# A change to a kernel

A Trainium2 kernel in raw Bass. Each change is traced through the code before it is run; then its result is given, and at the end why.

## The inputs

From the reference program:

~~~python
D_MODEL = 1024
BATCH = 1
SEQ = 256
DEPTH = 2
DEC_BATCH = 8
DEC_SEQ = 4
PAST_LEN = 256
PAGE_SIZE = 128
N_HEADS = 8
HEAD_DIM = D_MODEL // N_HEADS
IDX_HEADS = 8
IDX_DIM = 64
IDX_TOPK = 256
IDX_QBLOCK = 64
ATTN_SCALE = HEAD_DIM ** -0.5
ATTN_SPLITS = (N_HEADS * HEAD_DIM,
               2 * N_HEADS * HEAD_DIM,
               3 * N_HEADS * HEAD_DIM,
               3 * N_HEADS * HEAD_DIM + IDX_HEADS * IDX_DIM,
               3 * N_HEADS * HEAD_DIM + IDX_HEADS * IDX_DIM + IDX_DIM)
ATTN_IN = 3 * N_HEADS * HEAD_DIM + IDX_HEADS * IDX_DIM + IDX_DIM + IDX_HEADS
GM_CHUNK = 128
GM_WIDTH = D_MODEL
GM_GROUPS = 8
GM_GROUP_DIM = GM_WIDTH // GM_GROUPS
D_FF = 2816
N_EXPERTS = 8
TOP_K_EXPERTS = 2
D_FF_EXPERT = 3584
N_ATTN_LAYERS = (DEPTH + 1) // 2
N_GMLP_LAYERS = DEPTH // 2
EPS = 1e-6
NEG = -1e30
kernel_name = 'dsa_gmlp_hybrid_step'
~~~

The reference program's inputs, by name, type and shape:

~~~text
x_prompt: float32 [1, 256, 1024]
x_sample: float32 [8, 4, 1024]
cache_k: float32 [1, 20, 128, 8, 128]
cache_v: float32 [1, 20, 128, 8, 128]
cache_kidx: float32 [1, 20, 128, 64]
page_table: int32 [8, 2]
norm_mix: float32 [2, 1024]
norm_ffn: float32 [2, 1024]
attn_w_in: float32 [1, 1024, 3656]
attn_g_q: float32 [1, 128]
attn_g_k: float32 [1, 128]
attn_g_kidx: float32 [1, 64]
attn_w_out: float32 [1, 1024, 1024]
gm_w_in: float32 [1, 1024, 2048]
gm_ln_g: float32 [1, 1024]
gm_ln_b: float32 [1, 1024]
gm_w_s: float32 [1, 8, 128, 128]
gm_b_s: float32 [1, 8, 128]
gm_w_out: float32 [1, 1024, 1024]
ffn_w_gate: float32 [1, 1024, 2816]
ffn_w_up: float32 [1, 1024, 2816]
ffn_w_down: float32 [1, 2816, 1024]
moe_w_router: float32 [1, 1024, 8]
moe_w_gate: float32 [1, 8, 1024, 3584]
moe_w_up: float32 [1, 8, 1024, 3584]
moe_w_down: float32 [1, 8, 3584, 1024]
~~~

## The kernel

This version passes the check below. Parts that the changes do not touch are left out, as marked.

~~~python
import itertools
from contextlib import ExitStack
import concourse.bass as bass
from concourse import mybir
from concourse.alu_op_type import AluOpType as ALU
F32 = mybir.dt.float32
F32R = mybir.dt.float32r
I32 = mybir.dt.int32
ACT = mybir.ActivationFunctionType
AX = mybir.AxisListType
P = 128
D = 1024
KD = D // P
NP = 256
NSEQ, TS = 8, 4
NS = NSEQ * TS
T = NP + NS
ROWS = [P, P, NS]
H, HD = 8, 128
IH, ID = 8, 64
PAST = 256
PAGES = PAST // P
WS = PAST + TS
# ... lines 24 to 32 left out
NEG = -1e30
MARK = -3e38
MARKED = -2e38
SCALE = HD ** -0.5
MAXBLK = (T + P - 1) // P
# ... lines 38 to 43 stand in the diff
WD = 3
OW = 3
GATE, UP, DOWN = range(3)
HALF = SLOT // 2
BODY = []
# ... lines 49 to 61 left out
    def add(self, name, consumer):
        self.index[name] = len(self.order)
        self.order.append(consumer)
    def ap(self, name):
        return self.banks[self.index[name] % len(self.banks)]
    def full(self, name):
        return self.full_sem, self.index[name] + 1
    def freed(self, name):
        n = self.index[name]
        who = self.order[n]
        return self.freed_sem[who], self.order[:n + 1].count(who)
    def free_sem(self, name):
        return self.freed_sem[self.order[self.index[name]]]
    def room(self, engine, name):
        n = self.index[name] - len(self.banks)
        if n >= 0:
            who = self.order[n]
            engine.wait_ge(self.freed_sem[who], self.order[:n + 1].count(who))
def build(nc, a, out):
    ctx = ExitStack()
    def sem(name):
        return ctx.enter_context(nc.semaphore(name))
    def sb(name, shape, dt=F32, stack=None):
        return (stack or ctx).enter_context(nc.sbuf_tensor(name, shape, dt))
    def both(name, shape, stack=None):
        with ExitStack() as under:
            bits12 = sb(name + "_r", shape, F32R, stack=under)
        return sb(name, shape, stack=stack), bits12
    rings = [both(f"ring{i}", [P, SLOT]) for i in range(RING - 1)]
    idx = ExitStack()
    qiz = sb("qiz", [P, IH, T], stack=idx)
    qix = sb("qix", [P, NSEQ, IH, TS], stack=idx)
    kisq = sb("kisq", [P, T], stack=idx)
    rls = sb("rls", [P, 2, WS], stack=idx)
    selm4 = sb("selm4", [P, 2, NS, IH], stack=idx)
    idx.close()
    assert IH * T + NSEQ * NS + T + 2 * WS + 2 * NS * IH <= SLOT
# ... lines 99 to 105 stand in the diff
    upper = sb("upper", [P, P])
    iota = sb("iota", [P, P])
    epst = sb("epst", [P, 1])
    sum4 = sb("sum4", [P, NS])
    trunk = ExitStack()
    xT = sb("xT", [P, KD, T], stack=trunk)
    hT, hT_r = both("hT", [P, KD, T], trunk)
# ... lines 113 to 117 left out
    early = ExitStack()
    hE, hE_r = both("hE", [P, KD, T], early)
# ... lines 120 to 132 left out
    selw = sb("selw", [P, 2, NS], stack=early)
    kiT = sb("kiT", [P, T], stack=early)
    kitok = sb("kitok", [P, 3, ID], stack=early)
    sc0 = sb("sc0", [P, P], stack=early)
    sc1 = sb("sc1", [P, NP], stack=early)
    scs = sb("scs", [NS, WS], stack=early)
# ... lines 139 to 143 left out
    rl = big[:].rearrange("p (g c) -> p g c", g=6)
# ... lines 145 to 155 left out
    under = ExitStack()
# ... lines 157 to 160 left out
    sq2 = sb("sq2", [P, 2, T], stack=early)
    rt2 = sb("rt2", [P, 2, T], stack=early)
    qkv = ExitStack()
    wde = sb("wde", [P, WRING, 1024], F32R, stack=qkv)
    qkv.close()
    KT = sb("KT", [P, 2, H, P], stack=early)
    sm = sb("sm", [P, 2, CH], stack=early)
    st = sb("st", [P, 4, 8], stack=early)
    PT = sb("PT", [P, 2, CH], stack=early)
# ... lines 170 to 175 stand in the diff
    kip = sb("kip", [P, NSEQ * PAGES, 2, ID], stack=early)
    early.close()
    dense = ExitStack()
    wd = sb("wd", [P, WD, 1024], F32R, stack=dense)
    hL, hL_r = both("hL", [P, KD, T], dense)
    ffn = ExitStack()
    hh = sb("hh", [P, NFB, T], F32R, stack=ffn)
    hhl, hhl_r = both("hhl", [P, NFB, T], ffn)
# ... lines 184 to 266 left out
    a_full, a_act, a_dve = sem("a_full"), sem("a_act"), sem("a_dve")
    b_full, b_act, b_dve = sem("b_full"), sem("b_act"), sem("b_dve")
    A = Bank(banks[0:6], a_full, {"act": a_act, "dve": a_dve})
    B = Bank(banks[6:8], b_full, {"act": b_act, "dve": b_dve})
    w_in = [sem(f"w_in{i}") for i in range(RING)]
    x_in = [sem(f"x_in{i}") for i in range(3)]
    par_in, pt_in, kip_in, gm_in, wr_in, ws_in = (sem(n) for n in
        ("par_in", "pt_in", "kip_in", "gm_in", "wr_in", "ws_in"))
    const, zeros, chain, achain, pchain = (sem(n) for n in ("const", "zeros", "chain", "achain", "pchain"))
    sq_act, sq_dve, root, h_ready = (sem(n) for n in ("sq_act", "sq_dve", "root", "h_ready"))
# ... lines 277 to 282 stand in the diff
    v_head, v_tail, v_used, o_used = (sem(n) for n in ("v_head", "v_tail", "v_used", "o_used"))
    pair_ok, stat_zero, stat_head = (sem(n) for n in ("pair_ok", "stat_zero", "stat_head"))
    qz_ok = sem("qz_ok")
    stored, kv_stored = sem("stored"), sem("kv_stored")
    ln_ok, lnroot, ws_ok, wsS_ok = (sem(n) for n in ("ln_ok", "lnroot", "ws_ok", "wsS_ok"))
    mk_ok, mix_ok, ln_bad = (sem(n) for n in ("mk_ok", "mix_ok", "ln_bad"))
    moe_zero, neg_m1, ex_ok, sel_ok, items_ok = (sem(n) for n in ("moe_zero", "neg_m1", "ex_ok", "sel_ok", "items_ok"))
    d_head, d_tail, p_tail, d_used = (sem(n) for n in ("d_head", "d_tail", "p_tail", "d_used"))
    h_head, h_tail, hh_head, hh_tail = (sem(n) for n in ("h_head", "h_tail", "hh_head", "hh_tail"))
    q_head, q_tail, q_used = sem("q_head"), sem("q_tail"), sem("q_used")
    usq_ok, usum_ok, r_ok, rk_ok, silu_ok, prod_ok, gelu_ok = (sem(n) for n in
        ("usq_ok", "usum_ok", "r_ok", "rk_ok", "silu_ok", "prod_ok", "gelu_ok"))
    o_head, o_tail, wo_head, wo_tail, wo_used = (sem(n) for n in
        ("o_head", "o_tail", "wo_head", "wo_tail", "wo_used"))
    late_ok, cnt_ok, dup_ok, many = sem("late_ok"), sem("cnt_ok"), sem("dup_ok"), sem("many")
    second_hi = sem("second_hi")
    y_half = sem("y_half")
    hs_ok, gvo_ok, bs_ok = sem("hs_ok"), sem("gvo_ok"), sem("bs_ok")
    ss_zero, ss_ok, ssum_ok, rroot, uT_ok, wrg_ok = (sem(n) for n in
        ("ss_zero", "ss_ok", "ssum_ok", "rroot", "uT_ok", "wrg_ok"))
    t_full, pg_full, ga_full, sc_full = (sem(n) for n in ("t_full", "pg_full", "ga_full", "sc_full"))
    comb_ok, table_set, table_in, from_in, to_in, y_out = (sem(n) for n in
        ("comb_ok", "table_set", "table_in", "from_in", "to_in", "y_out"))
    x_set, z_set, xg_in, z_in, xtok_in = (sem(n) for n in ("x_set", "z_set", "xg_in", "z_in", "xtok_in"))
    end_stored = sem("end_stored")
    gathers, scatters, looks = sem("gathers"), sem("scatters"), sem("looks")
    heTh_ok, xgh_ok, hoh_ok, yh_ok = (sem(n) for n in ("heTh_ok", "xgh_ok", "hoh_ok", "yh_ok"))
    sg_ok, he_ok, heT_ok, xg_ok, pickT_ok, y_ok, pick_ok, sc_ok = (sem(n) for n in
        ("sg_ok", "he_ok", "heT_ok", "xg_ok", "pickT_ok", "y_ok", "pick_ok", "sc_ok"))
    SCORES = {3 + g: g for g in range(6)}
# ... lines 313 to 322 left out
    B.add("ki", "dve")
    B.add("kissq", "act")
    for q in range(4):
        A.add(("kipt", q), "act")
# ... lines 327 to 347 stand in the diff
    for m in range(3):
        for half in range(2):
            A.add(("kt", m, half), ("act", "dve")[half])
    for g in range(2):
# ... lines 352 to 435 left out
        last = min(4 * i + 3, NFB - 1)
# ... lines 437 to 452 left out
    for n, (name, _) in enumerate(stream):
# ... lines 454 to 462 left out
    F0 = len(quarters)
# ... lines 464 to 474 left out
    for n, (tile, _, _) in enumerate(quarters):
        first_of.setdefault(tile, n)
    VQ0 = first_of["v", 0]
    FD0, GU0, GV0, GU4, GO0 = (first_of[t] for t in (("fd", 0, 0), ("gu", 0), ("gv", 0), ("gu", 1), ("go", 0)))
    def in_tile(n, ring=ring):
        tile, kind, q = quarters[n]
        if kind == "rows":
# ... lines 482 to 488 left out
    def its_tails_ready(n):
        return (p_tail, n + 1) if n < F0 else (d_tail, n - F0 + 1)
    def its_heads(n):
        buf = wde[:, n % WRING, :] if n < F0 else wd[:, (n - F0) % WD, :]
# ... lines 493 to 498 stand in the diff
        place = KT[:].rearrange("p a h s -> p (a h s)") if b % 2 == 0 else \
            hE[:].rearrange("p k t -> p (k t)")[:, 0:PAGES * H * P]
        return place.rearrange("p (h g s) -> p h g s", h=H, g=PAGES)
    def of_pair(g, pg, e, part, bank=None):
        if bank is not None:
# ... lines 504 to 553 left out
    def _(sp):
        sp.dma_start(pt_i[0:1, :], a["page_table"].rearrange("(o b) n -> o (b n)", o=1)).then_inc(pt_in, 16)
        for m in range(1, 3):
            src = x_prompt[P * m:P * m + P, :] if m < 2 else x_sample
            sp.dma_start(xin[0:ROWS[m], m, :], src).then_inc(x_in[m], 16)
        for n, (name, _) in enumerate(stream):
            if held_before(n) is not None:
                sp.wait_ge(*stream[held_before(n)][1])
            if n == 1:
                sp.wait_ge(par_in, 16 * 8)
            if n == 3:
                sp.wait_ge(pt_in, 16)
                for j in range(NSEQ * PAGES):
                    pg = sp.value_load(pt_i[0:1, j:j + 1], min_val=0, max_val=n_pool - 1)
# ... lines 568 to 576 stand in the diff
                        sp.wait_ge(*A.freed((group, 2, half)))
                    for m in range(3):
                        sp.dma_start(rows_of(pair, m), rows[0:ROWS[m], m, :]).then_inc(kv_stored, 16)
            s, got = stream_slot(n), w_in[stream_slot(n)]
            if name == "qi":
                sp.dma_start(tile_cols(s, CH), cols(w_att, QI0, CH)).then_inc(got, 16)
            elif name == "kiwi":
                t = tile_cols(s, SMALLW)
                sp.dma_start(t[:, :, 0:ID], cols(w_att, KI0, ID)).then_inc(got, 16)
                sp.dma_start(t[:, :, ID:2 * ID], cols(w_att, KI0, ID)).then_inc(got, 16)
                sp.dma_start(t[:, :, 2 * ID:SMALLW], cols(w_att, WI0, IH)).then_inc(got, 16)
            elif name[0] in ("q", "k", "v"):
                c0 = {"q": Q0, "k": K0, "v": V0}[name[0]] + CH * name[1]
                sp.dma_start(tile_cols(s, CH), cols(w_att, c0, CH)).then_inc(got, 16)
            elif name[0] in ("kp", "vp"):
                for j in range(2 * PAGES):
                    pg = sp.value_load(pt_i[0:1, 4 * name[1] + j:4 * name[1] + j + 1], min_val=0, max_val=n_pool - 1)
                    src = cache[name[0]][bass.ds(pg, 1), :, :].rearrange("o s c -> (o s) c")
                    sp.dma_start(ring[s][:, D * j:D * j + D], src).then_inc(got, 16)
            elif name[0] == "wo":
                sp.dma_start(tile_cols(s, CH), cols(w_o, CH * name[1], CH)).then_inc(got, 16)
            elif name[0] in ("fg", "fu"):
                w = w_fg if name[0] == "fg" else w_fu
                width = min(CH, DFF - CH * name[1])
                sp.dma_start(tile_cols(s, width), cols(w, CH * name[1], width)).then_inc(got, 16)
            elif name[0] == "fd":
                _, half, part = name
# ... lines 604 to 607 left out
            elif name[0] in ("gv", "gu"):
                c0 = (D if name[0] == "gv" else 0) + CH * name[1]
                sp.dma_start(tile_cols(s, CH), cols(w_gi, c0, CH)).then_inc(got, 16)
            elif name[0] == "go":
                sp.dma_start(tile_cols(s, CH), cols(w_go, CH * name[1], CH)).then_inc(got, 16)
        def expert_tile(e, g, kind, c):
            s, got = expert_slot(g), w_in[expert_slot(g)]
            if kind != DOWN:
                w = a["moe_w_gate" if kind == GATE else "moe_w_up"][0]
                src = w[bass.ds(e, 1), :, CH * c:CH * c + CH].rearrange("o (k p) f -> p (o k) f", p=P)
                sp.dma_start(tile_cols(s, CH), src).then_inc(got, 16)
# ... lines 619 to 623 left out
        for g, (kind, c) in enumerate(PRO + BODY):
            if g < RING:
                sp.wait_ge(*stream[N0 + g - RING][1])
            else:
                sp.wait_ge(q_tail, U0 + 2 * (g - RING + 1))
            expert_tile(c // NCH, g, kind, c % NCH)
        sp.wait_ge(items_ok, 1)
        last_item = sp.value_load(cnt_i[0:1, 0:1], min_val=E - 1, max_val=ITEMS - 1)
        def expert_body(i, tiles):
            for t, (kind, c) in enumerate(tiles):
                g = len(PRO) + t
                sp.wait_ge(q_tail, i * HI + (U0 + 2 * (g - RING + 1)))
# ... lines 636 to 639 left out
        sp.wait_ge(sc_ok, 5)
        sp.dma_start(o_y[1][:, 0:CH], xtok[0:NS, 2, 0:CH]).then_inc(end_stored, 16)
        sp.wait_ge(end_stored, 16)
    @block.gpsimd
    def _(pool):
# ... lines 645 to 653 left out
        def select(t, op, fill, base, pattern, cm):
            return nc.gpsimd.affine_select(out=t, in_=t, compare_op=op, fill=fill, base=base, pattern=pattern,
                                           channel_multiplier=cm)
        memsets((ident[:], 0.0), (ones[:], 1.0), (epst[:], EPS))
        select(ident[:], ALU.not_equal, 1.0, 0, [[-1, P]], 1).then_inc(const, 1)
# ... lines 659 to 663 left out
        select(rep8[:].rearrange("k (j h t) -> k j h t", j=4, h=IH), ALU.not_equal, 1.0, 0,
               [[0, 4], [-1, IH], [0, TS]], 1)
        for g in range(2):
            select(selm4[:, g, :, :].rearrange("p (b t) h -> p b t h", t=TS), ALU.not_equal, 1.0, P * g,
                   [[-NS, NSEQ], [-1, TS], [-TS, IH]], 1)
        select(rep32[:].rearrange("k (j q) -> k j q", j=4), ALU.not_equal, 1.0, 0, [[0, 4], [-1, NS]], 1)
        select(rep4[:].rearrange("k (b t) -> k b t", t=TS), ALU.not_equal, 1.0, 0, [[0, NSEQ], [-1, TS]], 1)
        select(bmask[:], ALU.is_ge, 0.0, 0, [[-TS, NSEQ]], 1)
        link(select(vmask3[:], ALU.is_ge, 0.0, 0, [[-1, TS], [-TS, NSEQ]], 1))
        select(bmask[:], ALU.is_ge, 0.0, TS - 1, [[TS, NSEQ]], -1)
        select(vmask3[:], ALU.is_ge, 0.0, TS - 1, [[0, TS], [TS, NSEQ]], -1).then_inc(const, 1)
        pool.wait_ge(kip_in, 16 * NSEQ * PAGES)
        nc.gpsimd.tensor_copy(kip[:, :, 1, :], kip[:, :, 0, :]).then_inc(kip2_ok, 1)
        def tail_of(n):
# ... lines 678 to 691 stand in the diff
        nc.gpsimd.tensor_copy(qz[:, :, 0:TS].rearrange("p (h b) t -> p h b t", h=H),
                              qT[:, :, NP:T].rearrange("p h (b t) -> p h b t", t=TS)).then_inc(qz_ok, 1)
        pool.wait_ge(smask_ok, 2)
        select(sc0[:], ALU.is_ge, NEG, 0, [[-1, P]], 1)
        select(sc1[:], ALU.is_ge, NEG, P, [[-1, NP]], 1).then_inc(masked, 1)
# ... lines 697 to 699 left out
        for part in range(2):
            link(select(pair_pad[:, SEL0:SEL0 + H * NS].rearrange("p (h c) -> p h c", h=H)[:, :, 0:2 * TS]
# ... lines 702 to 708 left out
        select(wsT[:], ALU.is_ge, 0.0, 0, [[0, 8], [1, P]], -1).then_inc(ws_ok, 1)
# ... lines 710 to 719 left out
        last = nc.gpsimd.memset(htok[2 * NS:P, 4, :].bitcast(F32), 0.0)
# ... lines 721 to 752 left out
        for m in range(3):
            pool.dma_start(x_rows[P * m + P:P * m + P + ROWS[m], :], token_rows(m, 0).bitcast(F32)).then_inc(x_set, 16)
# ... lines 755 to 836 left out
    def _(act):
# ... lines 838 to 843 left out
        def copy(dst, src):
            return nc.scalar.activation(dst, src, ACT.Copy)
# ... lines 846 to 850 left out
        def heads_before(stop):
            while split[0] < stop:
# ... lines 853 to 857 left out
                copy(its_heads(n), in_tile(n)).then_inc(d_head, 1)
                split[0] += 1
        def h_heads(ready, seen, src=hL):
            for c in range(KD):
                act.wait_ge(ready, seen + c + 1)
                copy(hT_r[:, c, :], src[:, c, :]).then_inc(h_head, 1)
# ... lines 864 to 869 left out
        act.dma_start(small[34:35, 0:ID], a["attn_g_kidx"]).then_inc(par_in, 16)
        act.dma_start(small[34:35, ID:P], a["attn_g_kidx"]).then_inc(par_in, 16)
# ... lines 872 to 880 left out
        for c in range(KD):
            act.wait_ge(*A.full(("xt", c)))
            copy(xT[:, c, :], A.ap(("xt", c))[:, 0:T]).then_inc(a_act, 1)
# ... lines 884 to 888 left out
        def take_qi(p):
# ... lines 890 to 895 left out
            last.then_inc(a_act, 1)
        take_qi(0)
        act.wait_ge(*B.full(("ssq", 0)))
        nc.scalar.activation(rt[:], B.ap(("ssq", 0))[:, 0:T], ACT.Sqrt, bias=epst[:, 0:1], scale=1.0 / D)\
          .then_inc(b_act, 1)
# ... lines 901 to 903 left out
        heads_before(WRING)
        act.wait_ge(*B.full("ki"))
        nc.scalar.activation(kisq[:], B.ap("ki")[:, 0:T], ACT.Square).then_inc(kisq_ok, 1)
        for q in range(4):
            act.wait_ge(*A.full(("kipt", q)))
            copy(kipT[:, 4 * q:4 * q + 4, :], A.ap(("kipt", q))[:].rearrange("p (a s) -> p a s", a=4)).then_inc(a_act, 1)
        act.wait_ge(*B.full("kissq"))
# ... lines 911 to 942 stand in the diff
                nc.scalar.activation(rt2[:, j % 2, :], B.ap(("qkn", j))[:, 0:T], ACT.Sqrt, bias=epst[:, 0:1],
# ... lines 944 to 950 stand in the diff
        heads_before(F0)
        for m in range(3):
            act.wait_ge(*A.full(("v", m, 0)))
            copy(tok[0:ROWS[m], m, 0:CH], A.ap(("v", m, 0))[0:ROWS[m], :]).then_inc(a_act, 1)
        for m in range(3):
            act.wait_ge(*A.full(("kt", m, 0)))
            copy(ktok[0:ROWS[m], m, 0:CH], A.ap(("kt", m, 0))[0:ROWS[m], :]).then_inc(a_act, 1)
        def exps(u, rows, nh, w):
            act.wait_ge(neg_ok, u + 1)
            for j in range(nh):
                last = nc.scalar.activation(sm[0:rows, u % 2, w * j:w * j + w], sm[0:rows, u % 2, w * j:w * j + w],
                                            ACT.Exp, bias=st[0:rows, 2 * (u % 2), j:j + 1], scale=SCALE,
                                            accum_out=st[0:rows, 2 * (u % 2) + 1, j:j + 1])
            last.then_inc(exp_ok, 1)
        def take_kt(n):
# ... lines 966 to 968 left out
            copy(keys_of(n // 2)[:, 0:4, n % 2, :], A.ap(("ktr", n, 0))[:].rearrange("p (h s) -> p h s", h=4)).then_inc(a_act, 1)
        def value_head(n):
# ... lines 971 to 973 left out
            copy(value_heads(n), value_page(n)).then_inc(v_head, 1)
        def take_pair(i):
# ... lines 976 to 978 left out
            copy(so_sb[:, i % 2, 0:CH], A.ap(("ov", i, 0))[:]).then_inc(a_act, 1)
        def take_probabilities(u):
# ... lines 981 to 983 left out
            copy(PT[:, u % 2, :], A.ap(("pt", u))[:]).then_inc(a_act, 1)
        def take_unit(u):
# ... lines 986 to 988 left out
            copy(hT[:, mine[0]:mine[0] + nh, P * i:P * i + P],
                 A.ap(("o", u))[:, 0:nh * P].rearrange("p (h t) -> p h t", h=nh)).then_inc(a_act, 1)
# ... lines 991 to 1087 left out
        nc.scalar.activation(rk[0:NS, 2:3], sums[0:NS, T + 2 * E:T + 2 * E + 1], ACT.Sqrt, bias=epst[0:NS, 0:1],
                             scale=1.0 / D)
# ... lines 1090 to 1101 left out
        for half in range(2):
            heads_before(GV0 + QU * half + QU + WD)
            for m in range(3):
# ... lines 1105 to 1107 left out
                nc.scalar.activation(gv[0:r, m, CH * half:CH * half + CH], A.ap(("gv", m, half))[0:r, :], ACT.Gelu,
                                     scale=rk[0:r, m:m + 1]).then_inc(a_act, 1)
# ... lines 1110 to 1158 left out
        for half in range(2):
            if half:
                take_xtok(2, 1)
            for m in range(3):
                act.wait_ge(*A.full(("ho", m, half)))
                r = ROWS[m]
                nc.scalar.activation(token_rows(m, 0)[:, CH * half:CH * half + CH], A.ap(("ho", m, half))[0:r, :], ACT.Copy,
                                     scale=rtok[0:r, m:m + 1]).then_inc(hoh_ok, 1)
# ... lines 1167 to 1179 left out
        for m in range(3):
            nc.scalar.activation(ex[0:ROWS[m], m, :], ex[0:ROWS[m], m, :], ACT.Exp, bias=cden[0:ROWS[m], m, 0:1],
                                 scale=rtok[0:ROWS[m], m:m + 1], accum_out=cden[0:ROWS[m], m, 1:2]).then_inc(ex_ok, 1)
# ... lines 1183 to 1194 left out
        def act_body(i, tiles):
# ... lines 1196 to 1221 left out
            for half in range(2):
# ... lines 1223 to 1229 left out
                else:
                    nc.scalar.activation(ysb[:, part], banks[4 + half][:], ACT.Copy,
                                         scale=slots_to[:, 1:2].bitcast(F32))\
# ... lines 1233 to 1244 left out
    def _(dve):
# ... lines 1246 to 1259 left out
        def h_tail_of(c):
            turned[0] += 1
            dve.wait_ge(h_head, turned[0])
            v.tensor_tensor(hL_r[:, c, :], hL[:, c, :], hT_r[:, c, :].bitcast(F32), ALU.subtract).then_inc(h_tail, 1)
        def raw_tail(n, m, heads):
            turned[0] += 1
            dve.wait_ge(h_head, turned[0])
            v.scalar_tensor_tensor(out=hL_r[:, m, :], in0=xT[:, m, :], scalar=gT[:, 8 * n + m:8 * n + m + 1],
                                   in1=heads[:, m, :].bitcast(F32), op0=ALU.mult, op1=ALU.subtract).then_inc(h_tail, 1)
# ... lines 1269 to 1277 left out
        v.tensor_copy(gT[:], A.ap("par")[:, 0:35]).then_inc(a_dve, 1)
# ... lines 1279 to 1293 left out
        def take_qi(p):
# ... lines 1295 to 1300 left out
            last.then_inc(a_dve, 1)
# ... lines 1302 to 1311 left out
        v.tensor_copy(hs[:], hN[:, :, NP:T]).then_inc(hs_ok, 1)
        dve.wait_ge(*A.full("wi"))
        v.tensor_scalar(wi[:], A.ap("wi")[:, 0:2 * IH].rearrange("p (m h) -> p m h", m=2), IH ** -0.5, None, ALU.mult)
        v.tensor_scalar(wiT[:], A.ap("wi")[0:IH, 64:64 + NS], IH ** -0.5, None, ALU.mult).then_inc(a_dve, 1)
        dve.wait_ge(*B.full("ki"))
        for c in range(KD):
            dve.wait_ge(h_head, c + 1)
            v.tensor_tensor(hE_r[:, c, :], hN[:, c, :], hT_r[:, c, :].bitcast(F32), ALU.subtract).then_inc(h_tail, 1)
        dve.wait_ge(*B.freed("kissq"))
        link(v.reciprocal(rt[:], rt[:]))
        v.scalar_tensor_tensor(out=kiT[:], in0=B.ap("ki")[:, 0:T], scalar=gT[:, 34:35], in1=rt[:],
                               op0=ALU.mult, op1=ALU.mult).then_inc(b_dve, 1)
        dve.wait_ge(*A.freed("wi"))
        dve.wait_ge(*A.full("wrep"))
# ... lines 1326 to 1334 stand in the diff
            for i, scx in ((0, sc0), (1, sc1)):
                w = P * (i + 1)
                per = CH // w
# ... lines 1338 to 1344 stand in the diff
                    else:
                        ins = v.scalar_tensor_tensor(out=scx[:], in0=src, scalar=wi[:, i, h:h + 1], in1=scx[:],
                                                     op0=ALU.mult, op1=ALU.add)
                    if h == IH - 1:
                        ins.then_inc(score_ok, 1)
                        dve.wait_ge(score_ok, i + 1)
# ... lines 1351 to 1354 left out
        def rounds():
            for r in range(TOPK_S // 8 + 1):
                last = r == TOPK_S // 8
                link(v.max(m8[0:NS, :], scs[:]))
# ... lines 1359 to 1362 left out
            dve.wait_ge(masked, 1)
# ... lines 1364 to 1368 left out
            v.tensor_scalar(sc0[:], sc0[:], MARKED, NEG, ALU.is_gt, ALU.mult).then_inc(smask_ok, 1)
            v.tensor_scalar(sc1[:], sc1[:], MARKED, NEG, ALU.is_gt, ALU.mult).then_inc(smask_ok, 1)
            link(v.tensor_scalar(scs[:], scs[:], MARKED, NEG, ALU.is_gt, ALU.mult))
            link(v.tensor_tensor(scs[:, PAST:WS], scs[:, PAST:WS], madd_t[:], ALU.min))
            v.tensor_copy(madd_s[:, 0:PAST], scs[:, 0:PAST])
            link(v.tensor_scalar(scs[:, PAST:WS], scs[:, PAST:WS], NEG, None, ALU.subtract))
            own = madd_s[:, PAST:PAST + NS].rearrange("p (b t) -> p b t", t=TS)
            link(v.tensor_tensor(own, scs[:, PAST:WS].unsqueeze(1).broadcast_to([NS, NSEQ, TS]),
                                 bmask[:].unsqueeze(2).broadcast_to([NS, NSEQ, TS]), ALU.mult))
            v.tensor_scalar(madd_s[:, PAST:PAST + NS], madd_s[:, PAST:PAST + NS], NEG, None, ALU.add).then_inc(mk_ok, 1)
            yield
        choosing = itertools.chain(scores(), rounds())
        for n in range(16):
            dve.wait_ge(*B.freed(("qkn", n)))
            link(v.reciprocal(rt2[:, n % 2, :], rt2[:, n % 2, :]))
            dst, g = (qT, 32) if n < 8 else (kT, 33)
            v.scalar_tensor_tensor(out=dst[:, n % 8, :], in0=A.ap(("qk", n))[:, 0:T], scalar=gT[:, g:g + 1],
                                   in1=rt2[:, n % 2, :], op0=ALU.mult, op1=ALU.mult).then_inc(a_dve, 1)
            if n == 3:
                take_sample_scores()
            if n == V_AT:
                dve.wait_ge(*A.full(("vs", 1)))
                v.tensor_copy(tok[:, 2, CH:D], A.ap(("vs", 1))[:]).then_inc(a_dve, 1)
            for _ in range(0 if n < 4 else 1 if n < 9 else 2):
                next(choosing, None)
        for _ in choosing:
            pass
        for name, dst in (("v", tok), ("kt", ktok)):
            for m in range(3):
                r = ROWS[m]
                dve.wait_ge(*A.full((name, m, 1)))
                v.tensor_copy(dst[0:r, m, CH:D], A.ap((name, m, 1))[0:r, :]).then_inc(a_dve, 1)
        def softmax_in(u, rows, nh, w, bank, mask, freed=a_dve):
            half = sm[0:rows, u % 2, 0:nh * w].rearrange("p (h w) -> p h w", h=nh)
            if u >= 2:
                dve.wait_ge(*A.full(("pt", u - 2) if u - 2 < NU else ("spt", u - 2 - NU)))
            v.tensor_tensor(half, bank[0:rows, 0:nh * w].rearrange("p (h w) -> p h w", h=nh),
                            mask.unsqueeze(1).broadcast_to([rows, nh, w]), ALU.add).then_inc(freed, 1)
            return half
        def softmax_max(u, rows, nh, half, ready):
# ... lines 1409 to 1417 left out
        def take_kt(n):
# ... lines 1419 to 1421 left out
            v.tensor_copy(keys_of(n // 2)[:, 4:8, n % 2, :], A.ap(("ktr", n, 1))[:].rearrange("p (h s) -> p h s", h=4))\
             .then_inc(a_dve, 1)
# ... lines 1424 to 1427 left out
        def take_pair(i):
# ... lines 1429 to 1431 left out
            v.tensor_copy(so_sb[:, i % 2, CH:D], A.ap(("ov", i, 1))[:]).then_inc(a_dve, 1)
        dve.wait_ge(masked, 2)
        for b in range(NSEQ):
            if b == NU:
                dve.wait_ge(*A.full("mrep"))
                v.tensor_copy(maddr[:], A.ap("mrep")[:, 0:PAST + NS]).then_inc(a_dve, 1)
# ... lines 1438 to 1577 left out
        for _ in norming:
# ... lines 1579 to 1756 left out
    def _(pe):
        mm = nc.tensor.matmul
        tr = nc.tensor.transpose
# ... lines 1760 to 1807 left out
        def project_tokens_split(name, half, n0, tails, seen=None):
# ... lines 1809 to 1827 left out
            mm(A.ap((name, 2, half))[0:NS, :], sum4[:], sums[:, 2, CH * half:CH * half + CH], start=True, stop=True)\
                .then_inc(a_full, 1)
        start_counters(pe, q_used)
        pe.wait_ge(const, 1)
        for _ in range(15):
            mm(B.ap(("ssq", 0))[:, 0:P], ones[:], ident[:], start=True, stop=True)
        pe.wait_ge(par_in, 16 * 8)
        tr(A.ap("par")[:, 0:35], small[:], ident[0:35, 0:35]).then_inc(a_full, 1)
        for m in range(3):
            pe.wait_ge(x_in[m], 16)
        for c in range(KD):
# ... lines 1839 to 1842 left out
            last.then_inc(a_full, 1)
# ... lines 1844 to 1851 left out
        for p in range(2):
            project(("qi", p), w3("qi"), P * p, (hg_ready, 1) if p == 0 else None, hE)
            if p == 1:
                B.room(pe, ("ssq", 0))
                pe.wait_ge(sq_dve, 1)
                mm(B.ap(("ssq", 0))[:, 0:T], ones[:], hT[:, 0, :], start=True, stop=True).then_inc(b_full, 1)
        weights("kiwi")
        A.room(pe, "wi")
        for p in range(2, 4):
# ... lines 1861 to 1865 left out
            last.then_inc(a_full, 1)
# ... lines 1867 to 1870 left out
        last.then_inc(a_full, 1)
        read.then_inc(b_full, 1)
        pe.wait_ge(kip2_ok, 1)
        for q in range(4):
            A.room(pe, ("kipt", q))
            for j in range(4):
                last = tr(A.ap(("kipt", q))[:, P * j:P * j + P],
                          kip[:, 4 * q + j, :, :].rearrange("p a d -> p (a d)"), ident[:])
            last.then_inc(a_full, 1)
# ... lines 1880 to 1882 left out
        mm(A.ap("wrep")[:, 0:NS], rep8[:], wiT[:], start=True, stop=True).then_inc(a_full, 1)
        B.room(pe, "kissq")
        pe.wait_ge(kieps_ok, 1)
        mm(B.ap("kissq")[:, 0:T], ident[:], kieps[:], start=True, stop=False)
        pe.wait_ge(kisq_ok, 1)
# ... lines 1888 to 1930 stand in the diff
                    A.room(pe, ("vs", half))
                    weights(("v", half))
                    for c in range(KD):
                        rows = slice(NS * (c % 4), NS * (c % 4) + NS)
                        last = mm(A.ap(("vs", half))[rows, :], hs[:, c, :], w3(("v", half))[:, c, :],
                                  start=(c < 4), stop=(c >= 4), skip_group_check=True)
# ... lines 1937 to 1950 stand in the diff
            for half in range(2):
                to_tokens(("kt", m, half), kT, m, half, A.freed(("qk", 15)))
        pe.wait_ge(*A.freed(("v", 2, 0)))
        pe.wait_ge(*A.freed(("v", 2, 1)))
        def keys_turn(n):
            weights(("kp", n // 4))
            page = ring[slot[("kp", n // 4)]][:, D * (n % 4):D * (n % 4) + D]
            for q in range(2):
                A.room(pe, ("ktr", n, q))
                for j in range(4):
                    h = 4 * q + j
                    last = tr(A.ap(("ktr", n, q))[:, P * j:P * j + P], page[:, P * h:P * h + P], ident[:])
                last.then_inc(a_full, 1)
        def keys_dot(b):
# ... lines 1965 to 1969 left out
            for h in range(H):
                g, rows, q0 = h // 4, slice(NS * (h % 4), NS * (h % 4) + NS), NS * (NSEQ * h + b) - TS * b
# ... lines 1972 to 1975 left out
                if b == NSEQ - 1 and h % 4 == 3:
                    last.then_inc(b_full, 1)
            if b < NSEQ - 1:
                last.then_inc(kt_free, 1)
        def turn_probabilities(u):
# ... lines 1981 to 1984 left out
            last.then_inc(a_full, 1)
        def values_of_unit(u):
# ... lines 1987 to 1994 left out
            last.then_inc(a_full, 1)
# ... lines 1996 to 1998 left out
        for h in range(H):
            rows = slice(NS * (h % 4), NS * (h % 4) + NS)
            mm(B.ap(("ss", h // 4))[rows, PAST:PAST + NS], qT[:, h, NP:T], kT[:, h, NP:T], start=True, stop=False,
               skip_group_check=True)
        for b in range(NSEQ):
            if b == NU:
                A.room(pe, "mrep")
                pe.wait_ge(mk_ok, 1)
                mm(A.ap("mrep")[:, 0:PAST + NS], rep32[:], madd_s[:], start=True, stop=True).then_inc(a_full, 1)
# ... lines 2008 to 2058 left out
        def heads_of_pair(i):
            final = i == NSEQ // 2 - 1
            for h in range(H):
                if h % 4 == 0:
                    pe.wait_ge(*A.freed(("ov", i, h // 4)))
                rows, c0 = slice(NS * (h % 4), NS * (h % 4) + NS), SEL0 + NS * h - 2 * TS * i
# ... lines 2065 to 2069 left out
        for h in range(H):
            rows = slice(NS * (h % 4), NS * (h % 4) + NS)
# ... lines 2072 to 2131 left out
        for half in range(2):
            A.room(pe, ("gvs", half))
            weights(("gv", half))
            for c in range(KD):
                rows = slice(NS * (c % 4), NS * (c % 4) + NS)
# ... lines 2137 to 2171 left out
        def router(chunks):
            for c in chunks:
                pe.wait_ge(*A.freed(("go", c)))
            for c in chunks:
                rows = slice(NS * (c % 4), NS * (c % 4) + NS)
# ... lines 2177 to 2227 left out
        def gather_columns(half, bank):
            for m, low in ((0, 0), (0, 1), (1, 0), (1, 1), (2, 0)):
# ... lines 2230 to 2233 left out
                rows = token_rows(m, low) if m < 2 else htok[:, 4, :]
# ... lines 2235 to 2372 left out
~~~

## The check

Each version is built for the chip and then run in the instruction-level simulator with its race detector on. The run must end, and the outputs must be finite and agree with the reference within bounds. A version can fail by a data race, a semaphore race, a deadlock, NaN or inf, wrong values, a read of memory that it has not written, or a refusal by the build. The simulator fills memory that was never written with NaN and refuses most reads of bytes that still belong to an earlier tile. The race detector takes semaphore waits and drains, with what follows from them, as order. Queue order serves between TensorE's matmuls and transposes, except in the row-tile case below; on another engine it does not order a compute instruction's write after an earlier compute instruction's read, whatever the distance. It also counts as data races, when nothing orders them, two engines on one PSUM bank and 32-partition quadrant, reads included; two matmuls from different row tiles of one tiling mode into one bank and quadrant; and two Pool instructions in which different Q7 cores both read or both write the same 16 partitions, the cores being counted from each operand's start partition. A wait on an engine's compute instruction covers its earlier compute instructions. Most reads of SBUF or PSUM bytes last written under another tensor's name are refused, padding included.

## Change 1, to the kernel above

~~~diff
--- before.py
+++ after.py
@@ -38,6 +38,8 @@
 ITEMS = E * MAXBLK
 FAR = 1000.0
 V_AT = 11
+SQ = 3
+LAG = 2
 QU = 4
 WRING = 4
 NV = 5
@@ -99,7 +101,7 @@
     rings += [both(f"ring{RING - 1}", [P, SLOT])]
     ring, ring_r = zip(*rings)
     ident = sb("ident", [P, P])
-    ones = sb("ones", [P, P])
+    ones, ones_r = both("ones", [P, P])
     under = ExitStack()
     hs = sb("hs", [P, KD, NS], stack=under)
     under.close()
@@ -170,6 +172,8 @@
     pt_i = sb("pt_i", [1, NSEQ * PAGES], I32, stack=early)
     under = ExitStack()
     tok = sb("tok", [P, 3, D], stack=under)
+    with ExitStack() as norms:
+        sqs = sb("sqs", [P, 2 * SQ, T], F32R, stack=norms)
     qz = sb("qz", [P, H * NSEQ, NS], stack=under)
     under.close()
     kipT = sb("kipT", [P, NSEQ * PAGES, P], stack=early)
@@ -277,6 +281,7 @@
     par_ok, kisq_ok, kiroot, kiT_ok, kip2_ok, kieps_ok = (sem(n) for n in ("par_ok", "kisq_ok", "kiroot", "kiT_ok", "kip2_ok", "kieps_ok"))
     hg_ready = sem("hg_ready")
     score_ok, masked, smask_ok, selw_ok = (sem(n) for n in ("score_ok", "masked", "smask_ok", "selw_ok"))
+    sqh_ok, sql_ok = sem("sqh_ok"), sem("sql_ok")
     qsq, qroot, qk_ok = (sem(n) for n in ("qsq", "qroot", "qk_ok"))
     neg_ok, exp_ok, p_ok = (sem(n) for n in ("neg_ok", "exp_ok", "p_ok"))
     kt_free, part_used, own_ok = sem("kt_free"), sem("part_used"), sem("own_ok")
@@ -327,21 +332,22 @@
     A.add("wrep", "dve")
     for n in range(16):
         A.add(("qk", n), "dve")
-        if n:
-            B.add(("qkn", n - 1), "act")
+        if n >= LAG:
+            B.add(("qkn", n - LAG), "act")
         if n == 1:
-            A.add("kio", "act")
-            A.add(("iss", 0), "act")
+            B.add("kio", "act")
+            B.add(("iss", 0), "act")
         elif n == 2:
-            A.add(("iss", 1), "act")
+            B.add(("iss", 1), "act")
         elif n == 3:
-            A.add("isel", "dve")
+            B.add("isel", "dve")
         if n in SCORES:
-            A.add(("is", SCORES[n]), "act")
+            B.add(("is", SCORES[n]), "act")
         elif n == V_AT:
             A.add(("vs", 0), "act")
             A.add(("vs", 1), "dve")
-    B.add(("qkn", 15), "act")
+    for n in range(16 - LAG, 16):
+        B.add(("qkn", n), "act")
     for half in range(2):
         for m in range(3):
             A.add(("v", m, half), ("act", "dve")[half])
@@ -493,6 +499,10 @@
         return buf.rearrange("p (c f) -> p c f", c=2 if quarters[n][1] == "rows" else KD)
     def value_page(n, ring=ring):
         return ring[slot["vp", n // 4]][:, D * (n % 4):D * (n % 4) + D]
+    def square_head(n):
+        return sqs[:, n % SQ, :]
+    def square_tail(n):
+        return sqs[:, SQ + n % SQ, :]
     def value_heads(n):
         return vh[:, (2, 0, 1, 3, 4)[n % NV], :]
     def keys_of(b):
@@ -568,9 +578,9 @@
                     sp.dma_start(kip[:, j, 0, :], a["cache_kidx"][0][bass.ds(pg, 1), :, :].rearrange("o s d -> (o s) d"))\
                       .then_inc(kip_in, 16)
             if n == RING + 1:
-                sp.wait_ge(*A.full(("is", 5)))
+                sp.wait_ge(*B.full(("is", 5)))
                 sp.wait_ge(*A.freed("wrep"))
-                sp.wait_ge(*A.freed("isel"))
+                sp.wait_ge(*B.freed("isel"))
             if name == ("vp", 3):
                 for group, pair, rows in (("v", o_v, tok), ("kt", o_k, ktok)):
                     for half in range(2):
@@ -678,14 +688,26 @@
             pool.wait_ge(d_head, n + 1)
             nc.gpsimd.tensor_tensor(in_tile(n, ring_r), in_tile(n), its_heads(n).bitcast(F32), ALU.subtract)\
               .then_inc(p_tail, 1)
-        for n in range(VQ0):
+        def low_square(n):
+            if n >= SQ:
+                pool.wait_ge(*B.full(("qkn", n - SQ)))
+            pool.wait_ge(sqh_ok, n + 1)
+            nc.gpsimd.tensor_tensor(square_tail(n), sq2[:, n % 2, :], square_head(n).bitcast(F32), ALU.subtract)\
+              .then_inc(sql_ok, 1)
+        for n in range(WRING):
             tail_of(n)
-        pool.wait_ge(score_ok, 2)
-        select(sc0[:], ALU.is_ge, NEG, 0, [[-1, P]], 1)
-        select(sc1[:], ALU.is_ge, NEG, P, [[-1, NP]], 1).then_inc(masked, 1)
-        pool.wait_ge(*A.full(("vs", 1)))
-        for n in range(VQ0, F0):
+        for n in range(16):
+            low_square(n)
+            if n == VQ0 - WRING:
+                pool.wait_ge(*A.full(("vs", 1)))
+            tail_of(n + WRING)
+            if n == 12:
+                pool.wait_ge(score_ok, 2)
+                select(sc0[:], ALU.is_ge, NEG, 0, [[-1, P]], 1)
+                select(sc1[:], ALU.is_ge, NEG, P, [[-1, NP]], 1).then_inc(masked, 1)
+        for n in range(VQ0 + WRING, F0):
             tail_of(n)
+        pool.wait_ge(*B.full(("qkn", 15)))
         pool.wait_ge(*A.freed(("kipt", 3)))
         memsets((qz[:], 0.0))
         pool.wait_ge(*A.freed(("qk", H - 1)))
@@ -911,32 +933,36 @@
         nc.scalar.activation(rt[:], B.ap("kissq")[:, 0:T], ACT.Sqrt, scale=1.0 / P).then_inc(b_act, 1)
         def take_indexer(n):
             if n == 1:
-                act.wait_ge(*A.full("kio"))
-                kio = A.ap("kio")[:, 0:3 * P].rearrange("p (m d) -> p m d", m=3)
+                act.wait_ge(*B.full("kio"))
+                kio = B.ap("kio")[:, 0:3 * P].rearrange("p (m d) -> p m d", m=3)
                 copy(kitok[:, 0:2, :], kio[:, 0:2, 0:ID])
-                copy(kitok[0:NS, 2, :], kio[0:NS, 2, 0:ID]).then_inc(a_act, 1)
+                copy(kitok[0:NS, 2, :], kio[0:NS, 2, 0:ID]).then_inc(b_act, 1)
             if n in (1, 2):
                 g = n - 1
-                act.wait_ge(*A.full(("iss", g)))
-                nc.scalar.activation(rls[:, g, :], A.ap(("iss", g))[:, 0:WS], ACT.Relu, scale=ID ** -0.5)\
-                  .then_inc(a_act, 1)
+                act.wait_ge(*B.full(("iss", g)))
+                nc.scalar.activation(rls[:, g, :], B.ap(("iss", g))[:, 0:WS], ACT.Relu, scale=ID ** -0.5)\
+                  .then_inc(b_act, 1)
             elif n in SCORES:
                 g = SCORES[n]
                 act.wait_ge(h_tail, KD)
-                act.wait_ge(*A.full(("is", g)))
-                nc.scalar.activation(rl[:, g, :], A.ap(("is", g))[:], ACT.Relu, scale=ID ** -0.5).then_inc(a_act, 1)
+                act.wait_ge(*B.full(("is", g)))
+                nc.scalar.activation(rl[:, g, :], B.ap(("is", g))[:], ACT.Relu, scale=ID ** -0.5).then_inc(b_act, 1)
             elif n == V_AT:
                 act.wait_ge(*A.full(("vs", 0)))
                 copy(tok[:, 2, 0:CH], A.ap(("vs", 0))[:]).then_inc(a_act, 1)
-        for n in range(17):
+        for n in range(16 + LAG):
             if n < 16:
                 act.wait_ge(*A.full(("qk", n)))
                 if n >= 2:
-                    act.wait_ge(*B.full(("qkn", n - 2)))
+                    act.wait_ge(sql_ok, n - 1)
                 nc.scalar.activation(sq2[:, n % 2, :], A.ap(("qk", n))[:, 0:T], ACT.Square).then_inc(qsq, 1)
+                if n >= SQ:
+                    act.wait_ge(*B.full(("qkn", n - SQ)))
+                act.wait_ge(qsq, n + 1)
+                copy(square_head(n), sq2[:, n % 2, :]).then_inc(sqh_ok, 1)
                 heads_before(n + 1 + WRING)
-            if n >= 1:
-                j = n - 1
+            if n >= LAG:
+                j = n - LAG
                 act.wait_ge(*B.full(("qkn", j)))
                 if j >= 2:
                     act.wait_ge(*A.freed(("qk", j - 2)))
@@ -944,7 +970,7 @@
                                      scale=1.0 / HD).then_inc(b_act, 1)
             take_indexer(n)
             if n == 9:
-                act.wait_ge(*A.freed("kio"))
+                act.wait_ge(*B.freed("kio"))
                 for m in range(3):
                     store(rows_of(o_ki, m), kitok[0:ROWS[m], m, :])
         nc.scalar.activation(rt[0:1, 0:1], epst[0:1, 0:1], ACT.Exp)
@@ -1326,9 +1352,9 @@
         v.tensor_tensor(selw[:, 0, :], selm[:, 0, :], A.ap("wrep")[:, 0:NS], ALU.mult)
         v.tensor_tensor(selw[:, 1, :], selm[:, 1, :], A.ap("wrep")[:, 0:NS], ALU.mult).then_inc(a_dve, 1)
         def take_sample_scores():
-            dve.wait_ge(*A.full("isel"))
-            v.tensor_copy(scs[:], A.ap("isel")[0:NS, 0:WS]).then_inc(a_dve, 1)
-            dve.wait_ge(*A.freed("isel"))
+            dve.wait_ge(*B.full("isel"))
+            v.tensor_copy(scs[:], B.ap("isel")[0:NS, 0:WS]).then_inc(b_dve, 1)
+            dve.wait_ge(*B.freed("isel"))
             link(v.tensor_tensor(scs[:, PAST:WS], scs[:, PAST:WS], vmask[:], ALU.mult))
             link(v.tensor_tensor(scs[:, PAST:WS], scs[:, PAST:WS], madd_t[:], ALU.add))
         def scores():
@@ -1338,7 +1364,7 @@
                 for h in range(IH):
                     g, j = (h // per, h % per) if i == 0 else (2 + h // per, h % per)
                     if j == 0:
-                        dve.wait_ge(*A.freed(("is", g)))
+                        dve.wait_ge(*B.freed(("is", g)))
                     src = rl[:, g, w * j:w * j + w]
                     if h == 0:
                         ins = v.tensor_scalar(scx[:], src, wi[:, i, h:h + 1], None, ALU.mult)
@@ -1888,43 +1914,43 @@
         mm(B.ap("kissq")[:, 0:T], ones[:], kisq[:], start=False, stop=True).then_inc(b_full, 1)
         def indexer(n):
             if n == 1:
-                A.room(pe, "kio")
+                B.room(pe, "kio")
                 pe.wait_ge(*B.freed("ki"))
                 for m in range(3):
-                    last = tr(A.ap("kio")[0:ROWS[m], P * m:P * m + P], kiT[:, P * m:P * m + ROWS[m]], ident[:])
-                last.then_inc(a_full, 1)
+                    last = tr(B.ap("kio")[0:ROWS[m], P * m:P * m + P], kiT[:, P * m:P * m + ROWS[m]], ident[:])
+                last.then_inc(b_full, 1)
                 pe.wait_ge(*A.freed(("qi", 2)))
                 pe.wait_ge(*A.freed(("qi", 3)))
             if n in (1, 2):
                 g = n - 1
-                A.room(pe, ("iss", g))
+                B.room(pe, ("iss", g))
                 for j in range(4):
                     b = 4 * g + j
-                    rows = A.ap(("iss", g))[NS * j:NS * j + NS, :]
+                    rows = B.ap(("iss", g))[NS * j:NS * j + NS, :]
                     q = qix[:, b, :, :].rearrange("p h t -> p (h t)")
                     pe.wait_ge(*A.freed(("kipt", b // 2)))
                     mm(rows[:, 0:PAST], q, kipT[:, 2 * b:2 * b + 2, :].rearrange("p a s -> p (a s)"),
                        start=True, stop=True)
                     last = mm(rows[:, PAST:WS], q, kiT[:, NP + TS * b:NP + TS * b + TS], start=True, stop=True)
-                last.then_inc(a_full, 1)
+                last.then_inc(b_full, 1)
             if n == 3:
-                A.room(pe, "isel")
+                B.room(pe, "isel")
                 pe.wait_ge(*A.freed("wrep"))
                 for g in range(2):
-                    pe.wait_ge(*A.freed(("iss", g)))
-                    last = mm(A.ap("isel")[0:NS, 0:WS], selw[:, g, :], rls[:, g, :], start=(g == 0), stop=(g == 1))
-                last.then_inc(a_full, 1)
+                    pe.wait_ge(*B.freed(("iss", g)))
+                    last = mm(B.ap("isel")[0:NS, 0:WS], selw[:, g, :], rls[:, g, :], start=(g == 0), stop=(g == 1))
+                last.then_inc(b_full, 1)
             if n in SCORES:
                 g = SCORES[n]
-                A.room(pe, ("is", g))
+                B.room(pe, ("is", g))
                 i = 0 if g < 2 else 1
                 w = P * (i + 1)
                 per = CH // w
                 for j in range(per):
                     h = (g if i == 0 else g - 2) * per + j
-                    last = mm(A.ap(("is", g))[:, w * j:w * j + w], qiz[:, h, P * i:P * i + P], kiT[:, 0:w],
+                    last = mm(B.ap(("is", g))[:, w * j:w * j + w], qiz[:, h, P * i:P * i + P], kiT[:, 0:w],
                               start=True, stop=True)
-                last.then_inc(a_full, 1)
+                last.then_inc(b_full, 1)
             if n == V_AT:
                 pe.wait_ge(hs_ok, 1)
                 for half in range(2):
@@ -1937,14 +1963,17 @@
                     last.then_inc(a_full, 1)
         def head_ssq(n):
             B.room(pe, ("qkn", n))
-            pe.wait_ge(qsq, n + 1)
-            mm(B.ap(("qkn", n))[:, 0:T], ones[:], sq2[:, n % 2, :], start=True, stop=True).then_inc(b_full, 1)
+            pe.wait_ge(sqh_ok, n + 1)
+            mm(B.ap(("qkn", n))[:, 0:T], ones_r[:], square_head(n), start=True, stop=False)
+            pe.wait_ge(sql_ok, n + 1)
+            mm(B.ap(("qkn", n))[:, 0:T], ones_r[:], square_tail(n), start=False, stop=True).then_inc(b_full, 1)
         for n in range(16):
             project_split(("qk", n), n, hE_r, 1 if n == 0 else None)
-            if n:
-                head_ssq(n - 1)
+            if n >= LAG:
+                head_ssq(n - LAG)
             indexer(n)
-        head_ssq(15)
+        for n in range(16 - LAG, 16):
+            head_ssq(n)
         for half in range(2):
             project_tokens_split("v", half, VQ0 + QU * half, hE_r)
         for m in range(3):
~~~

### Trace

1. Hunks in order.
 - Constants `SQ = 3`, `LAG = 2`.
 - `ones` becomes `ones, ones_r = both("ones", ...)`: one place, two tensor names.
 - New `sqs` [P, 6, T] F32R, after `tok`, popped before `qz`.
 - New semaphores `sqh_ok`, `sql_ok`.
 - Bank order: `kio`, `iss`, `isel` and `is` go from A (6 banks) to B (2 banks); `qkn` lags by 2.
 - Helpers `square_head`, `square_tail`.
 - SP waits: A becomes B for `is` 5 and `isel`.
 - Pool: `low_square`, interleaved with `tail_of`; the mask selects move to n = 12.
 - ACT: indexer takes through B, a new head copy, waits on `sql_ok` and `qkn`.
 - DVE: `isel` through B and `b_dve`; the waits for `is` through B.
 - PE: indexer into B; `head_ssq` becomes two F32R matmuls with `ones_r`.

2. Space and overlap of `sqs`. T = 288, so it takes 6·288·4 = 6912 bytes, at 12288..19200 past the start of `tok`; `qz` takes 64·32·4 = 8192 at the same start, so the stack's peak does not grow. After `under.close()`, `kipT` takes 0..8192 and `kip` 8192..16384, so `kip` overlaps `sqs`. Could ACT write `square_head(0)` while PE still reads `kip`? ACT earlier waits `*A.full(("kipt", q))` for q = 0..3, which follows the last PE transpose. Pool's tail write waits `sqh_ok`, behind that. `qz` is cleared after `pool.wait_ge(*B.full(("qkn", 15)))`. The `vs` copies fill `tok[:, 2, :]`, bytes 8192..12288, and miss `sqs`. Closed.

3. Reuse in `sq2` and `sqs`. At n = 2 ACT waits `sql_ok` ≥ 1: Pool has read `sq2[0]`, and Pool had waited `sqh_ok` ≥ 1, so ACT's own copy had read it too. At n = 3 ACT waits `B.full(("qkn", 0))`, given after both matmuls on slot 0. `low_square(3)` repeats that wait for the tail. At n = 15 the numbers are `sql_ok` ≥ 14 and `qkn` 12. The same-engine read after write is covered by `act.wait_ge(qsq, n + 1)`. Closed.

4. Operands of the new Pool op: SBUF only, 128 partitions from partition 0 on all three, so each Q7 core keeps its own 16 partitions; no PSUM. The matmul writes 288 fp32 = 1152 bytes, inside one 2 KiB bank, head with `start=True` and tail with `start=False`. The group opens and closes with nothing between the two matmuls, so the bank's written bits are kept, as the Trainium skill's PSUM page asks of an accumulation group. Closed.

5. Who writes `ones_r`? `both` allocates `name + "_r"`, pops it, and allocates `name` over the same bytes: two tensors, two names. The constant is filled by `memsets((ident[:], 0.0), (ones[:], 1.0), (epst[:], EPS))`, under `ones`. `ones_r` is a name born in this diff, so no unchanged left-out line can mention it, and the diff uses it only in `mm(B.ap(("qkn", n))[:, 0:T], ones_r[:], square_head(n), ...)` and its tail twin. So every byte read through `ones_r` was last written under `ones`.

6. Do other pairs behave likewise? `hT_r` is written by `copy(hT_r[:, c, :], ...)`, `hE_r` by `tensor_tensor(hE_r[:, c, :], ...)`, `ring_r` by `tail_of`, `hL_r` by `h_tail_of`. Each is filled under its own name before it is read. `ones_r` has no such write. The check refuses most reads of bytes last written under another tensor's name, so the first `head_ssq` should meet that refusal.

7. Is that read reached? PE at n = 2 runs `head_ssq(0)`. The B order there is `kissq`, `kio`, `iss` 0, `qkn` 0, `iss` 1. `B.room` for `qkn` 0 needs `kio` freed, which ACT does at its n = 1 after `qk` 1 is full. `kio` itself needs `ki` freed by DVE after `kissq` is freed; `iss` 0 needs `kissq` freed. None of these depends on `qkn` 0. `sqh_ok` ≥ 1 comes from ACT's n = 0. The read is reached.

8. Further along, the two-bank ring. From n = 3 the B order is `qkn` 1, `isel`, `is` 0, `qkn` 2, `is` 1, `qkn` 3. At PE n = 4, `B.room(pe, ("qkn", 2))` looks two entries back: `isel`, consumer "dve". That free is the `b_dve` increment in `take_sample_scores()`, which DVE calls under `if n == 3:`, after `dve.wait_ge(*B.freed(("qkn", n)))` with n = 3. `qkn` 3 is freed by ACT's Sqrt after PE's `head_ssq(3)`, at PE n = 5. PE cannot get there from n = 4. So PE waits for DVE, DVE for ACT, ACT for PE: a closed cycle. In the old order `isel` lay in A with six banks, and `qkn` had B alone, so no such loop formed.

9. Pool's wait at n = 12 for `score_ok` ≥ 2 holds back `low_square(13)`. Whether DVE's scores finish by its n = 12 turns on where `scores` yields, in left-out lines; not decided, and it lies behind step 8 anyway. `tail_of(16)` waits `vs` 1, which PE gives at n = 11, needing only squares up to 9. No loop there.

10. Ranking. Two faults are certain on every schedule: the read of `ones_r` at PE n = 2, and the cycle over `isel` from PE n = 4. The read comes two trips earlier and would stop the run on the spot; the hang shows only once every engine has stalled. The forecast is a refused read of bytes owned by another name, with a deadlock behind it should that read be let through.

Verdict before the run: it reads memory that it has not written, or goes out of bounds (chance of passing: 3 in 100).

### Result

The version read memory that it had not written, or went out of bounds.

~~~text
RuntimeError: Attempt to read data for sbuf tensor ones_r (id: 26) accessed memory that's potentially conflicting with
  - ones (line 87, 
~~~

## Trying a fix

Steps 5 and 6 found it: `ones_r` (id 26) is read over bytes filled under `ones`, allocated at line 87 by `both`; the message is cut after that. A repair needs bytes written under the name that is read, and must also open step 8's `isel` cycle; step 9's undecided `score_ok` wait is moved as well.

~~~diff
--- before.py
+++ after.py
@@ -102,5 +102,5 @@
     ring, ring_r = zip(*rings)
     ident = sb("ident", [P, P])
-    ones, ones_r = both("ones", [P, P])
+    ones = sb("ones", [P, P])
     under = ExitStack()
     hs = sb("hs", [P, KD, NS], stack=under)
@@ -175,4 +175,5 @@
     with ExitStack() as norms:
         sqs = sb("sqs", [P, 2 * SQ, T], F32R, stack=norms)
+        ones_r = sb("ones_r", [P, P], F32R, stack=norms)
     qz = sb("qz", [P, H * NSEQ, NS], stack=under)
     under.close()
@@ -341,5 +342,5 @@
             B.add(("iss", 1), "act")
         elif n == 3:
-            B.add("isel", "dve")
+            A.add("isel", "dve")
         if n in SCORES:
             B.add(("is", SCORES[n]), "act")
@@ -581,5 +582,5 @@
                 sp.wait_ge(*B.full(("is", 5)))
                 sp.wait_ge(*A.freed("wrep"))
-                sp.wait_ge(*B.freed("isel"))
+                sp.wait_ge(*A.freed("isel"))
             if name == ("vp", 3):
                 for group, pair, rows in (("v", o_v, tok), ("kt", o_k, ktok)):
@@ -702,8 +703,7 @@
                 pool.wait_ge(*A.full(("vs", 1)))
             tail_of(n + WRING)
-            if n == 12:
-                pool.wait_ge(score_ok, 2)
-                select(sc0[:], ALU.is_ge, NEG, 0, [[-1, P]], 1)
-                select(sc1[:], ALU.is_ge, NEG, P, [[-1, NP]], 1).then_inc(masked, 1)
+        pool.wait_ge(score_ok, 2)
+        select(sc0[:], ALU.is_ge, NEG, 0, [[-1, P]], 1)
+        select(sc1[:], ALU.is_ge, NEG, P, [[-1, NP]], 1).then_inc(masked, 1)
         for n in range(VQ0 + WRING, F0):
             tail_of(n)
@@ -951,4 +951,6 @@
                 act.wait_ge(*A.full(("vs", 0)))
                 copy(tok[:, 2, 0:CH], A.ap(("vs", 0))[:]).then_inc(a_act, 1)
+        act.wait_ge(const, 1)
+        copy(ones_r[:], ones[:])
         for n in range(16 + LAG):
             if n < 16:
@@ -1353,7 +1355,7 @@
         v.tensor_tensor(selw[:, 1, :], selm[:, 1, :], A.ap("wrep")[:, 0:NS], ALU.mult).then_inc(a_dve, 1)
         def take_sample_scores():
-            dve.wait_ge(*B.full("isel"))
-            v.tensor_copy(scs[:], B.ap("isel")[0:NS, 0:WS]).then_inc(b_dve, 1)
-            dve.wait_ge(*B.freed("isel"))
+            dve.wait_ge(*A.full("isel"))
+            v.tensor_copy(scs[:], A.ap("isel")[0:NS, 0:WS]).then_inc(a_dve, 1)
+            dve.wait_ge(*A.freed("isel"))
             link(v.tensor_tensor(scs[:, PAST:WS], scs[:, PAST:WS], vmask[:], ALU.mult))
             link(v.tensor_tensor(scs[:, PAST:WS], scs[:, PAST:WS], madd_t[:], ALU.add))
@@ -1935,10 +1937,10 @@
                 last.then_inc(b_full, 1)
             if n == 3:
-                B.room(pe, "isel")
+                A.room(pe, "isel")
                 pe.wait_ge(*A.freed("wrep"))
                 for g in range(2):
                     pe.wait_ge(*B.freed(("iss", g)))
-                    last = mm(B.ap("isel")[0:NS, 0:WS], selw[:, g, :], rls[:, g, :], start=(g == 0), stop=(g == 1))
-                last.then_inc(b_full, 1)
+                    last = mm(A.ap("isel")[0:NS, 0:WS], selw[:, g, :], rls[:, g, :], start=(g == 0), stop=(g == 1))
+                last.then_inc(a_full, 1)
             if n in SCORES:
                 g = SCORES[n]
~~~

`ones_r` takes 512 bytes after `sqs`, 7424 in all, under `qz`'s 8192; `sqh_ok` orders its copy before the matmuls. `isel` in A makes `qk` 9 wait for DVE's n = 3 instead of `qkn` 2. The mask selects now follow all squares, so `score_ok` cannot hold them back. The remaining risk is a hidden early wait for `masked` or an unseen overlap or race; passing is more likely than not. Chance of passing: 72 in 100.

The patched version passed the check.

The pass confirms that separate bytes, written under the name that is read, cure the refused read. The `isel` and Pool hunks were not run alone, and the patched version was not run on a chip. `isel`'s return to A opens the cycle but gives up that part of the change. The Pool hunk is a precaution resting on left-out lines, where `scores` yields; it gives up the mask selects' place among the squares.

## Why change 1 failed

The deciding rule is the check's stated one: most reads of SBUF or PSUM bytes last written under another tensor's name are refused, and this matmul's read of `ones_r` is one of them. Before the change `ones` was one tensor, filled and read under its own name.

The second fault's rule is that of a bank ring: a tile's room waits for the consumer of the tile one ring length earlier, and that consumer must not need, directly or through other engines, the tile that waits or anything issued after it. It may wait for tiles issued before that one. With `qkn` alone in B and `isel` in A, no such loop formed.

On a chip this read would likely fetch those ones, since the code puts them there before PE's `const` wait; not run. So this fault concerns only the checker. The `isel` hunks cure a separate deadlock, which a chip would meet as well.

The trace in hindsight. Steps 5 to 7 decided it.

Step 8's second fault recounts correctly. The patched version does not have it: with `isel` in A, the room of `qkn` 2 in B waits for `qkn` 1, which ACT frees at its n = 3. The tile that waits for `isel` is now `qk` 9, and DVE frees `isel` after `qkn` 3, issued at PE n = 5. No run shows the hang itself, since the refusal came first.

Step 9 left the Pool wait on `score_ok` to left-out lines. The patched version's pass does not decide it, since there the wait stands behind `low_square(15)`.

To carry over. When a change adds a second typed name over an existing constant's place, check that the fill is made under the name that is read. When it moves tiles into a smaller bank ring, walk each tile's room wait back to the consumer that frees it, and then follow what that consumer itself waits for.
